# A change to a kernel

A Trainium2 kernel in Tile. Each change is traced through the code before it is run; then its result is given, and at the end why.

## The inputs

From the reference program:

~~~python
D_MODEL = 2048
BATCH = 1
SEQ = 512
DEPTH = 1
GRID_W = 64
CTX_LEN = 256
D_HGRN = 1024
HGRN_HEADS = 8
HGRN_HEAD_DIM = D_HGRN // HGRN_HEADS
CHUNK = 64
D_POOL = 512
POOL_WINDOWS = (2, 4, 8, 16)
POOL_GROUP = D_POOL // len(POOL_WINDOWS)
D_CONV = 512
D_FF = 5632
D_IN = 5 * D_HGRN + D_POOL + 3 * D_CONV
ALPHA = (2 * DEPTH) ** 0.25
BETA = (8 * DEPTH) ** -0.25
EPS = 1e-6
F_MIN = 1e-30
F32 = jnp.float32
kernel_name = 'hybrid_hgrn2_pool_shortconv_dit'
_first_inputs = setup_inputs
_narrow_inputs = setup_inputs
_drawn_inputs = setup_inputs
def setup_inputs(seed: int = 0):
    key = jax.random.key(seed)
    ks = iter(jax.random.split(key, 24))
    def nrm(shape, s):
        return s * jax.random.normal(next(ks), shape, F32)
    D = D_MODEL
    return {
        'x': nrm((BATCH, SEQ, D), 1.0),
        'c': nrm((BATCH, D), 1.0),
        'ctx': nrm((BATCH, CTX_LEN, D), 1.0),
        'c_ctx': nrm((D,), 1.0),
        'w_ada': nrm((DEPTH, D, 6 * D), 0.5 * D ** -0.5),
        'b_ada': nrm((DEPTH, 6 * D), 0.01),
        'w_in': nrm((DEPTH, D, D_IN), D ** -0.5),
        'lb_logits': nrm((2, DEPTH, D_HGRN), 0.5),
        'hgrn_norm_w': 1.0 + nrm((DEPTH, D_HGRN), 0.02),
        'pool_w': nrm((DEPTH, len(POOL_WINDOWS), POOL_GROUP, POOL_GROUP), POOL_GROUP ** -0.5),
        'pool_scale': 1.0 + nrm((DEPTH, D_POOL), 0.1),
        'conv_w': nrm((DEPTH, 3, D_CONV), 3 ** -0.5),
        'w_out': nrm((DEPTH, D, D), BETA * D ** -0.5),
        'ln1_g': 1.0 + nrm((DEPTH, D), 0.02),
        'ln1_b': nrm((DEPTH, D), 0.02),
        'w_up': nrm((DEPTH, D, 2 * D_FF), D ** -0.5),
        'ffn_conv_w': nrm((DEPTH, 3, D_FF), 3 ** -0.5),
        'ffn_conv_b': nrm((DEPTH, D_FF), 0.01),
        'w_down': nrm((DEPTH, D_FF, D), BETA * D_FF ** -0.5),
        'ln2_g': 1.0 + nrm((DEPTH, D), 0.02),
        'ln2_b': nrm((DEPTH, D), 0.02),
    }
def setup_inputs(seed=0):
    import zlib
    import numpy as np
    out = dict(_first_inputs(seed))
    spreads = {}
    factors = {'ctx': 29.852,
     'c_ctx': 8.0,
     'b_ada': 8.0,
     'hgrn_norm_w': 167.369,
     'pool_scale': 30.467,
     'ln1_g': 22.132,
     'ln1_b': 21.603,
     'ffn_conv_b': 200.0,
     'ln2_g': 23.742,
     'ln2_b': 24.108,
     'w_up': 3.088,
     'ffn_conv_w': 3.788,
     'w_down': 3.095}
    for name, (base, spread) in spreads.items():
        noise = np.random.default_rng([zlib.crc32(name.encode()), seed]).standard_normal(out[name].shape)
        drawn = base * np.exp(spread * noise) if base else spread * noise
        out[name] = jnp.asarray(drawn.astype(out[name].dtype))
    for name, factor in factors.items():
        out[name] = (out[name] * factor).astype(out[name].dtype)
    return out
def setup_inputs(seed=0):
    out = dict(_narrow_inputs(seed))
    wider = {'hgrn_norm_w': 3.13, 'pool_scale': 3.13, 'conv_w': 6.85, 'ln2_g': 3.21, 'ln2_b': 3.18}
    for name, times in wider.items():
        mean = out[name].mean()
        out[name] = (mean + times * (out[name] - mean)).astype(out[name].dtype)
    return out
def setup_inputs(seed=0):
    import zlib
    import numpy as np
    out = dict(_drawn_inputs(seed))
    spreads = {}
    factors = {}
    for name, (base, spread) in spreads.items():
        noise = np.random.default_rng([zlib.crc32(name.encode()), seed]).standard_normal(out[name].shape)
        drawn = base * np.exp(spread * noise) if base else spread * noise
        out[name] = jnp.asarray(drawn.astype(out[name].dtype))
    for name, factor in factors.items():
        out[name] = (out[name] * factor).astype(out[name].dtype)
    return out
~~~

## The kernel

This version passes the check below. Parts that the changes do not touch are left out, as marked.

~~~python
from contextlib import ExitStack
import numpy as np
import concourse.bass as bass
import concourse.tile as tile
from concourse import mybir
from concourse.masks import make_identity
F32 = mybir.dt.float32
F32R = mybir.dt.float32r
U8 = mybir.dt.uint8
AF = mybir.ActivationFunctionType
ALU = mybir.AluOpType
PSUM = bass.MemoryType.PSUM
P = 128
D = 2048
KT = D // P
L = 512
LC = 256
NTT = L // P
H = 8
DH = 1024
# ... lines 21 to 36 left out
NB, NU = 4, 2
def vw(ap, dims, off=0):
    return bass.AP(tensor=ap.tensor, offset=ap.offset + off,
                   ap=[list(ap.ap[0])] + [list(d) for d in dims])
def host_constants():
# ... lines 42 to 55 left out
    inv = np.zeros((P, 4, 64), np.float32)
    for g, w in enumerate(POOL_WINDOWS):
        cnt = np.minimum(t + w // 2, 64) - np.maximum(t - w // 2, 0)
        inv[:, g] = (1.0 / cnt.astype(np.float32))[None]
    return {"k_masks": masks, "k_sel": sel, "k_inv": inv}
class Kernel:
    def __init__(self, ctx, tc, I, out):
        self.tc, self.nc, self.I, self.out = tc, tc.nc, I, out
# ... lines 64 to 67 left out
        self.acts = ctx.enter_context(tc.tile_pool(name="acts", bufs=1, side="right"))
        self.dram = ctx.enter_context(tc.tile_pool(name="spill", bufs=1, space=bass.MemoryType.DRAM))
        self.ps = ctx.enter_context(tc.tile_pool(name="ps", bufs=1, space=PSUM))
        self.ahead = 0
    def mmbank(self, name, dt=F32):
        return self.ps.tile([P, 512], dt, name=name, tag="mm", bufs=5)
    def glbank(self, name):
        return self.ps.tile([P, 512], F32, name=name, tag="gl", bufs=3)
    def a2(self, name, dt=F32R, n=512):
        return self.acts.tile([P, n], dt, name=name, tag="a2", bufs=34)
    def wload(self, name, src, n, cols, split=True, lo_engine=None):
        nc = self.nc
        with self.tc.high_priority(offset=self.ahead):
            raw = self.wts.tile([P, n, cols], F32, name=f"wr_{name}", tag="wr", bufs=3)
# ... lines 82 to 84 left out
            hi = self.wts.tile([P, n, cols], F32R, name=f"wh_{name}", tag="wh", bufs=2)
            lo = self.wts.tile([P, n, cols], F32R, name=f"wl_{name}", tag="wl", bufs=2)
            nc.scalar.copy(out=hi, in_=raw)
# ... lines 88 to 90 left out
        mm = self.nc.tensor.matmul
        mm(out=out, lhsT=st[0], rhs=mv[0], start=start, stop=False)
        mm(out=out, lhsT=st[0], rhs=mv[1], start=False, stop=False)
        mm(out=out, lhsT=st[1], rhs=mv[0], start=False, stop=stop)
# ... lines 95 to 109 left out
    def setup(self):
        nc, I, pp = self.nc, self.I, self.persist
# ... lines 112 to 116 left out
        nc.scalar.copy(out=self.ones_r, in_=vw(self.ones[:, :], [[0, 4], [1, 32]]))
# ... lines 118 to 128 left out
        for _, a in parts:
# ... lines 130 to 139 left out
    def setup_columns1(self, pool):
        nc, I, pp = self.nc, self.I, self.persist
# ... lines 142 to 146 left out
        cc = vw(c2, [[1, 2 * KT]])
        sg = pool.tile([P, 2 * KT], F32, name="sg_c")
        nc.scalar.activation(out=sg, in_=cc, func=AF.Sigmoid)
        self.csil = pp.tile([P, 2 * KT], F32, name="csil")
        nc.vector.tensor_tensor(out=self.csil, in0=cc, in1=sg, op=ALU.mult)
# ... lines 152 to 156 left out
        nc, I, pp = self.nc, self.I, self.persist
# ... lines 158 to 164 left out
    def setup_columns3(self, pool):
        nc, I, pp = self.nc, self.I, self.persist
# ... lines 167 to 170 left out
        nc.vector.tensor_copy(out=self.masks, in_=mf)
        self.columns(pool, [("ffn_w0", f(I["ffn_conv_w"][0, 0])), ("ffn_w1", f(I["ffn_conv_w"][0, 1]))], "c")
        self.columns(pool, [("ffn_w2", f(I["ffn_conv_w"][0, 2]))], "d")
        lg = self.cols["lb"]
        e = pp.tile([P, 2 * H], F32, name="lb_e")
        mx = pool.tile([P, 2 * H], F32, name="lb_mx")
# ... lines 177 to 183 stand in the diff
        nc.vector.tensor_tensor(out=pr, in0=e, in1=s, op=ALU.mult)
        self.lb = pp.tile([P, 2 * H], F32, name="lb_lo")
        nc.vector.tensor_tensor(out=self.lb, in0=pr, in1=pr, op=ALU.subtract)
        self.oml = pp.tile([P, 2 * H], F32, name="lb_oml")
        nc.vector.tensor_scalar(out=self.oml, in0=self.lb, scalar1=-1.0, scalar2=1.0,
                                op0=ALU.mult, op1=ALU.add)
    def norm_in(self, src, tiles, rp, name):
        nc = self.nc
        for t, chunks in enumerate(tiles):
            st = rp.tile([P, 4, 6], F32, name=f"st_{name}{t}", tag="st", bufs=2)
            for q, xs in enumerate(chunks):
                nc.vector.bn_stats(out=st[:, q], in_=xs)
            mv = rp.tile([P, 2], F32, name=f"mv_{name}{t}", tag="mv", bufs=2)
            nc.vector.bn_aggr(out=mv, in_=st)
            r = self.rstd(rp, mv[:, 1:2], f"ln_{name}{t}", "ln")
            nmr = rp.tile([P, 1], F32, name=f"nmr_{name}{t}", tag="nmr", bufs=2)
# ... lines 200 to 206 left out
    def load_in(self, xp, rp):
        nc = self.nc
        last = xp.tile([P, NTT, 512], F32, name="x_last", tag="s0", bufs=1)
        self.xn = []
        for t in range(NTT):
            chunks = []
            for j in range(4):
                c = self.a2(f"xn_{t}_{j}", F32) if j < 3 else last[:, t]
                nc.sync.dma_start(out=c, in_=self.I["x"][0, t * P:(t + 1) * P, 512 * j:512 * j + 512])
                chunks.append(c)
            self.xn.append(chunks)
    def place_ctx(self, rp):
        self.cn = []
        for t in range(LC // P):
            self.cn.append([self.a2(f"cn_{t}_{j}", F32) if j < 1 else
                            rp.tile([P, 512], F32, name=f"cn_{t}_{j}", tag="hc", bufs=18) for j in range(4)])
    def ada_first(self, rp, k0, n):
# ... lines 224 to 227 left out
        for q in range(KT // kp):
            pieces = []
            for s in range(2):
                if n == 1:
                    raw = self.a2(f"ada_{k0}_{q}_{s}", F32).rearrange("p (k c) -> p k c", k=kp)
                else:
                    pool, tag = ((self.xp, "k"), (rp, "xn"))[s]
# ... lines 235 to 237 left out
                pieces.append(raw)
# ... lines 239 to 244 left out
        sb = rp.tile([P, nf], F32, name=f"adas_{k0}", tag="adas", bufs=1)
        nc.scalar.copy(out=sb, in_=pa[:, 0:nf])
        pc = self.glbank(f"adac_{k0}")
        for k in range(n):
            nc.tensor.matmul(out=pc[:, 4 * k:4 * k + 4], lhsT=sb[:, k * P:(k + 1) * P], rhs=self.sel[:, 0:4],
                             start=True, stop=True)
        m = self.mods1[:, 4 * k0:4 * (k0 + n)].rearrange("p (k j) -> p k j", j=4)
        pv = pc[:, 0:4 * n].rearrange("p (k j) -> p k j", j=4)
        bc = self.cols["b_ada"]
        nc.vector.tensor_tensor(out=m[:, :, 0:2], in0=pv[:, :, 0:2],
                                in1=vw(bc, [[1, n], [0, 2]], k0), op=ALU.add)
        nc.vector.scalar_tensor_tensor(out=m[:, :, 2:4], in0=pv[:, :, 2:4], scalar=1.0,
                                       in1=vw(bc, [[1, n], [0, 2]], KT + k0), op0=ALU.add, op1=ALU.add)
    def modulate1(self, xp, rp, k0, n):
        nc = self.nc
        m = lambda k, i: self.mods1[:, 4 * k + i:4 * k + i + 1]
        tmp = xp.tile([P, n, L], F32, name=f"tx_{k0}", tag="v", bufs=2)
        for e in range(n):
# ... lines 263 to 265 left out
            for t in range(NTT):
                nc.tensor.transpose(out=pt[:, t * P:(t + 1) * P], in_=self.xn[t][k // 4][:, fs], identity=self.ident)
            nc.vector.tensor_scalar(out=tmp[:, e], in0=pt, scalar1=m(k, 2), scalar2=m(k, 0), op0=ALU.mult, op1=ALU.add)
            h, l = self.a2(f"hxh_{k}"), self.a2(f"hxl_{k}")
            nc.scalar.copy(out=h, in_=tmp[:, e])
            (nc.vector if k0 < 2 else nc.gpsimd).tensor_tensor(out=l, in0=tmp[:, e], in1=h.bitcast(F32), op=ALU.subtract)
            self.hxh.append(h)
            self.hxl.append(l)
    def modulate1_ctx(self, rp, k0, n):
        nc = self.nc
        m = lambda k, i: self.mods1[:, 4 * k + i:4 * k + i + 1]
        tmp = rp.tile([P, n, LC], F32, name=f"tc_{k0}", tag="tc", bufs=1)
        pt = self.glbank(f"cT_{k0}")
        for e in range(n):
# ... lines 280 to 284 left out
            nc.scalar.activation(out=tmp[:, e], in_=ps, func=AF.Identity, scale=m(k, 3), bias=m(k, 1))
        h = rp.tile([P, n, LC], F32R, name=f"hch_{k0}", tag="hc", bufs=18)
        l = rp.tile([P, n, LC], F32R, name=f"hcl_{k0}", tag="hc", bufs=18)
        nc.scalar.copy(out=h, in_=tmp)
        nc.gpsimd.tensor_tensor(out=l, in0=tmp, in1=h.bitcast(F32), op=ALU.subtract)
        for e in range(n):
            self.hch.append(h[:, e])
            self.hcl.append(l[:, e])
    def proj_T(self, banks, wt, kts, hi, lo, first, last, shared=False):
        wh, wl = wt
        for j, k in enumerate(kts):
            for h in range(2):
                self.mm3(banks[h], (wh[:, j, h * P:(h + 1) * P], wl[:, j, h * P:(h + 1) * P]),
                         (hi[k], lo[k]),
                         start=(first and j == 0 and (h == 0 or not shared)),
                         stop=(last and j == len(kts) - 1 and (h == 1 or not shared)))
    def proj_N(self, banks, wt, kts, hi, lo, ntt, first, last):
        wh, wl = wt
        for j, k in enumerate(kts):
            for t in range(ntt):
                tk = slice(t * P, (t + 1) * P)
                self.mm3(banks[t // 2][:, (t % 2) * 256:(t % 2) * 256 + 256],
                         (hi[k][:, tk], lo[k][:, tk]), (wh[:, j, :], wl[:, j, :]),
                         start=(first and j == 0 and t % 2 == 0),
                         stop=(last and j == len(kts) - 1 and t % 2 == 1))
    def ramp(self, xp, rp):
        nc, w = self.nc, self.I["w_in"][0]
# ... lines 312 to 319 stand in the diff
            if first:
                nc.scalar.copy(out=dst, in_=src)
            else:
                nc.vector.tensor_tensor(out=dst, in0=src, in1=dst, op=ALU.add)
        def advance(k_end):
            while ada and ada[0][0] < k_end:
                k0, n = ada.pop(0)
                self.ada_first(rp, k0, n)
# ... lines 328 to 341 stand in the diff
        self.place_ctx(rp)
        for k in range(X_FIRST):
# ... lines 344 to 350 stand in the diff
                    nc.sync.dma_start(out=c, in_=self.I["ctx"][0, t * P:(t + 1) * P, 512 * j:512 * j + 512])
        self.norm_in(self.I["ctx"][0], self.cn, rp, "c")
        self.modulate1_ctx(rp, 0, X_FIRST)
        ada = [(sum(ADA_BLOCKS[:i]), n) for i, n in enumerate(ADA_BLOCKS)]
        ada = [b for b in ada if b[0] >= X_FIRST]
        k0 = 0
        for kb, nk in enumerate(K_BLOCKS):
            nxt = K_BLOCKS[kb + 1] if kb + 1 < len(K_BLOCKS) else 0
            kts = list(range(k0, k0 + nk))
            first = kb == 0
            if not first:
                advance(k0 + nk + nxt)
            self.ahead = 50 if first else AHEAD
            for ty in range(3):
                for p in range(4):
                    n = 4 // nk
# ... lines 367 to 374 stand in the diff
                        put(accV[p], b, first)
                    else:
                        self.proj_T([b[:, 0:LC], b[:, LC:512]], wt, kts, self.hch, self.hcl, True, True, shared=True)
                        put(accC[ty - 1][p], b, first)
            if first:
                advance(nk + nxt)
                self.setup_columns3(rp)
            k0 += nk
        self.S0 = xp.tile([P, 2, H, P], F32, name="S0", tag="s0", bufs=1)
        for p in range(4):
            for d in range(2):
                z = accC[d][p]
                kp = rp.tile([P, 2, 512], F32, name=f"ckp_{d}_{p}", tag="xn", bufs=2)
                k, pr = kp[:, 0], kp[:, 1]
                nc.scalar.activation(out=k, in_=z, func=AF.Sigmoid, scale=-1.0)
                nc.scalar.activation(out=z, in_=z, func=AF.Sigmoid)
                for h in range(2):
                    col = d * H + 2 * p + h
# ... lines 393 to 395 left out
                    if d == 0:
                        nc.vector.tensor_tensor_scan(
                            out=vw(pr, [[-1, LC - 1]], h * LC + LC - 1), data0=vw(z[:, :], [[-1, LC - 1]], h * LC + LC - 1),
                            data1=vw(self.zero[:, :], [[0, LC - 1]]), initial=1.0, op0=ALU.mult, op1=ALU.add)
                        ks = k[:, h * LC:h * LC + LC - 1]
                        nc.vector.tensor_tensor(out=ks, in0=ks, in1=pr[:, h * LC + 1:(h + 1) * LC], op=ALU.mult)
                    else:
                        nc.vector.tensor_tensor_scan(
                            out=pr[:, h * LC:h * LC + LC - 1], data0=z[:, h * LC:h * LC + LC - 1],
                            data1=vw(self.zero[:, :], [[0, LC - 1]]), initial=1.0, op0=ALU.mult, op1=ALU.add)
# ... lines 406 to 409 left out
                    nc.tensor.transpose(out=pt[:, i * P:(i + 1) * P], in_=k[:, i * P:(i + 1) * P], identity=self.ident)
                nc.scalar.copy(out=z, in_=pt)
                pst = self.glbank(f"cst_{d}_{p}")
                for h in range(2):
                    for i in range(2):
                        nc.tensor.matmul(out=pst[:, h * P:(h + 1) * P], lhsT=z[:, (2 * h + i) * P:(2 * h + i + 1) * P],
# ... lines 416 to 422 stand in the diff
                                op0=ALU.mult, op1=ALU.add)
        nc.vector.tensor_scalar(out=s, in0=s, scalar1=F_MIN, scalar2=None, op0=ALU.max)
    def gate_k(self, s, col):
        self.nc.scalar.activation(out=s, in_=s, func=AF.Copy, scale=self.oml[:, col:col + 1])
    def gates(self, zsrc, T, K, d, col):
        nc = self.nc
        nc.scalar.activation(out=K[:, d], in_=zsrc, func=AF.Sigmoid, scale=-1.0)
        nc.scalar.activation(out=T[:, 1 - d], in_=zsrc, func=AF.Sigmoid)
        self.gate_f(T[:, 1 - d], col)
        self.gate_k(K[:, d], col)
    def proj_x(self, name, c0, natural=False):
        w = self.I["w_in"][0]
        b = [self.mmbank(f"px_{name}_{i}") for i in range(2)]
        for q in range(4):
            wt = self.wload(f"x_{name}_{q}", w[512 * q:512 * q + 512, c0:c0 + 256], 4, 256)
            self.background()
            kts = list(range(4 * q, 4 * q + 4))
            if natural:
                self.proj_N(b, wt, kts, self.hxh, self.hxl, NTT, q == 0, q == 3)
# ... lines 442 to 487 stand in the diff
        A3 = A.rearrange("p (c t) -> p c t", c=4)
        Qa, Ka = Q[:, :, :], K[:, :, :]
        T2 = gp.tile([P, 2, L // 2], F32, name=f"T2_{hd}", tag="T2", bufs=2)
        cur, ts_, oth, tso = T[:, :, :], L, T2[:, :, :], L // 2
        n = L
        for li, m in enumerate(LEVELS):
            nb = L // (2 * m)
            kc = gp.tile([P, L], F32, name=f"kc_{hd}_{m}", tag="kc", bufs=2)
            nc.scalar.copy(out=vw(kc[:, :], [[2 * m, nb], [m, 2], [1, m]]),
                           in_=vw(Ka, [[2 * m, nb], [L + m, 2], [1, m]]))
            pl = self.glbank(f"lv_{hd}_{m}")
            for c in range(4):
                nc.tensor.matmul(out=pl[:, c * P:(c + 1) * P], lhsT=kc[:, c * P:(c + 1) * P],
                                 rhs=vw(Qa, [[2 * m, 64 // m], [L + m, 2], [1, m]], c * P), start=True, stop=True)
            if li == 0:
                nc.scalar.copy(out=A, in_=pl)
                kd = gp.tile([P, L], F32, name=f"kd_{hd}", tag="kc", bufs=2)
                nc.gpsimd.tensor_tensor(out=kd, in0=K[:, 0], in1=K[:, 1], op=ALU.add)
                pd = self.glbank(f"dg_{hd}")
                for c in range(4):
                    nc.tensor.matmul(out=pd[:, c * P:(c + 1) * P], lhsT=kd[:, c * P:(c + 1) * P],
                                     rhs=q[:, c * P:(c + 1) * P], start=True, stop=True)
                self.put_masked(A3, pd, 0)
            else:
                self.put_masked(A3, pl, li)
            qv = vw(Qa, [[2 * m, nb], [L + m, 2], [1, m]])
            nc.vector.tensor_tensor(out=qv, in0=qv, in1=vw(cur, [[2, nb], [ts_ - 1, 2], [0, m]], 1), op=ALU.mult)
            kf = vw(Ka, [[2 * m, nb], [1, m]])
            kb = vw(Ka, [[2 * m, nb], [1, m]], L + m)
            nc.gpsimd.tensor_tensor(out=kf, in0=kf, in1=vw(cur, [[2, nb], [0, m]], ts_ + 1), op=ALU.mult)
            nc.gpsimd.tensor_tensor(out=kb, in0=kb, in1=vw(cur, [[2, nb], [0, m]]), op=ALU.mult)
            nc.vector.tensor_tensor(out=vw(oth, [[tso, 2], [1, nb]]), in0=vw(cur, [[ts_, 2], [2, nb]]),
                                    in1=vw(cur, [[ts_, 2], [2, nb]], 1), op=ALU.mult)
# ... lines 521 to 525 left out
        for d in range(2):
            pk = self.glbank(f"kTp_{hd}_{d}")
            for i in range(3):
                nc.tensor.transpose(out=pk[:, i * P:(i + 1) * P], in_=K[:, d, (i + d) * P:(i + d + 1) * P],
                                    identity=self.ident)
            nc.scalar.copy(out=kT[:, d].rearrange("p a b -> p (a b)"), in_=pk[:, 0:3 * P])
            yield
            pu = self.glbank(f"U_{hd}_{d}")
            for i in range(3):
                nc.tensor.matmul(out=pu[:, i * P:(i + 1) * P], lhsT=kT[:, d, i], rhs=V[:, i + d], start=True, stop=True)
# ... lines 536 to 538 left out
            for i in order:
                c = i + d
                nc.vector.scalar_tensor_tensor(out=S[:, d, i], in0=prev, scalar=vw(cur, [[1, 1]], (1 - d) * ts_ + c),
# ... lines 542 to 546 left out
        for c in range(4):
            tk = slice(c * P, (c + 1) * P)
            nc.tensor.matmul(out=po[:, tk], lhsT=A[:, tk], rhs=V[:, c], start=True, stop=False)
            nc.tensor.matmul(out=po[:, tk], lhsT=Q[:, 1, tk], rhs=states[0][c], start=False, stop=False)
            nc.tensor.matmul(out=po[:, tk], lhsT=Q[:, 0, tk], rhs=states[1][c], start=False, stop=True)
        ss = gp.tile([P, 4], F32, name=f"ss_{hd}", tag="ss", bufs=2)
        on = gp.tile([P, L], F32, name=f"on_{hd}", tag="sig", bufs=1)
# ... lines 554 to 564 left out
        o = gp.tile([P, L], F32, name=f"ot_{hd}", tag="o", bufs=16)
        nc.vector.scalar_tensor_tensor(out=o, in0=pt, scalar=self.cols["norm_w"][:, hd:hd + 1], in1=gs,
                                       op0=ALU.mult, op1=ALU.mult)
        self.o[hd] = o
    def put_masked(self, A3, pl, i):
        self.nc.vector.copy_predicated(out=A3, mask=vw(self.masks[:, i], [[0, 4], [1, P]]),
                                       data=pl.rearrange("p (c t) -> p c t", c=4))
    def background(self):
        n, self.bg_calls = self.bg_calls, self.bg_calls + 1
        if self.steps:
            next(self.steps[0], None)
            if n < len(LEVELS) or n >= len(LEVELS) + TAIL_LAG:
                next(self.steps[1], None)
        self.bg_due += 3.0
        while self.bg_due >= 1.0:
            self.bg_due -= 1.0
            next(self.bg, None)
    def ada_rest(self, gp):
        nc, w = self.nc, self.I["w_ada"][0]
# ... lines 584 to 590 stand in the diff
                    rs = self.ada_sum(gp, *done)
                if done is not None and k == 9:
                    self.ada_columns(done[0], rs)
                    if g == 16:
                        return
                if g < 16:
                    raw = gp.tile([P, 512], F32, name=f"a2_{g}_{k}", tag="wa", bufs=6)
                    nc.sync.dma_start(out=raw, in_=w[k * P:(k + 1) * P, c0:c0 + 512])
                    if k == 0:
                        nc.vector.tensor_scalar(out=acc, in0=raw, scalar1=self.csil[:, 0:1], scalar2=None, op0=ALU.mult)
                    else:
                        nc.vector.scalar_tensor_tensor(out=acc, in0=raw, scalar=self.csil[:, k:k + 1], in1=acc,
                                                       op0=ALU.mult, op1=ALU.add)
                    yield
            done = (g, acc)
    def ada_sum(self, gp, g, acc):
        nc = self.nc
        pr = self.glbank(f"a2r_{g}")
        for i in range(4):
            nc.tensor.matmul(out=pr[32 * i:32 * i + 32, 0:P], lhsT=self.ones,
                             rhs=acc[:, i * P:(i + 1) * P], start=True, stop=True)
        rs = gp.tile([P, P], F32, name=f"a2s_{g}", tag="sqr", bufs=1)
        nc.scalar.copy(out=rs, in_=pr[:, 0:P])
        return rs
    def ada_columns(self, g, rs):
        nc = self.nc
        pc = self.glbank(f"a2c_{g}")
        nc.tensor.matmul(out=pc[:, 0:4], lhsT=rs, rhs=self.sel[:, 4:8], start=True, stop=True)
        dst = self.mods2[:, 4 * g:4 * g + 4]
        bc = self.cols["b_ada"][:, 2 * KT + 4 * g:2 * KT + 4 * g + 4]
        if g // 4 == 2:
            nc.vector.scalar_tensor_tensor(out=dst, in0=pc[:, 0:4], scalar=1.0, in1=bc, op0=ALU.add, op1=ALU.add)
        else:
            nc.vector.tensor_tensor(out=dst, in0=pc[:, 0:4], in1=bc, op=ALU.add)
    def row_prepare(self, name, base, j, dg=None):
        nc = self.nc
        if dg is None:
            dg = self.a2(f"dg_{name}_{j}", F32)
        dh, dl = self.a2(f"dh_{name}_{j}"), self.a2(f"dl_{name}_{j}")
# ... lines 630 to 633 left out
        nc.scalar.copy(out=dh, in_=dg)
        nc.vector.tensor_tensor(out=dl, in0=dg, in1=dh.bitcast(F32), op=ALU.subtract)
        return dh, dl
    def row_chunk(self, pool, name, j, parts, tag):
        nc = self.nc
        pb = self.glbank(f"row_{name}_{j}")
        nc.tensor.matmul(out=pb, lhsT=self.ones_r, rhs=parts[0], start=True, stop=False)
        nc.tensor.matmul(out=pb, lhsT=self.ones_r, rhs=parts[1], start=False, stop=True)
# ... lines 642 to 671 stand in the diff
                wlen -= s
                nc.vector.tensor_tensor(out=sums[:, :, 0:wlen], in0=src[:, :, 0:wlen], in1=src[:, :, s:s + wlen],
# ... lines 674 to 680 stand in the diff
            nc.tensor.matmul(out=py, lhsT=pw[:, g], rhs=dd.rearrange("p r t -> p (r t)"), start=True, stop=True)
            o = gp.tile([P, L], F32, name=f"op_{g}", tag="o", bufs=16)
            nc.scalar.activation(out=o, in_=py, func=AF.Copy, scale=self.cols["pool_scale"][:, g:g + 1])
            self.o[H + g] = o
    def conv(self, gp, p):
        nc = self.nc
# ... lines 687 to 697 stand in the diff
            n = 2 * p + i
            nc.vector.tensor_tensor(out=cg[i], in0=b[i], in1=cg[i], op=ALU.mult)
            y = gp.tile([P, L], F32, name=f"cy_{p}_{i}", tag="o", bufs=16)
            nc.scalar.activation(out=y, in_=cg[i], func=AF.Copy, scale=cw[:, 4 + n:5 + n])
            c3 = cg[i].rearrange("p (r t) -> p r t", t=64)
            y3 = y.rearrange("p (r t) -> p r t", t=64)
            nc.vector.scalar_tensor_tensor(out=y3[:, :, 1:64], in0=c3[:, :, 0:63], scalar=cw[:, n:n + 1],
                                           in1=y3[:, :, 1:64], op0=ALU.mult, op1=ALU.add)
            nc.vector.scalar_tensor_tensor(out=y3[:, :, 0:63], in0=c3[:, :, 1:64], scalar=cw[:, 8 + n:9 + n],
                                           in1=y3[:, :, 0:63], op0=ALU.mult, op1=ALU.add)
            ys.append(y)
        b = self.proj_x(f"cb{p}", base + 256 * p)
        for i in range(2):
            nc.vector.tensor_tensor(out=ys[i], in0=b[i], in1=ys[i], op=ALU.mult)
            self.o[H + 4 + 2 * p + i] = ys[i]
    def split_o(self):
        nc = self.nc
        self.oh, self.ol = [], []
        for k in range(KT):
            h, l = self.a2(f"oh_{k}"), self.a2(f"ol_{k}")
            nc.scalar.copy(out=h, in_=self.o[k])
            nc.vector.tensor_tensor(out=l, in0=self.o[k], in1=h.bitcast(F32), op=ALU.subtract)
            self.oh.append(h)
            self.ol.append(l)
    def out_half(self, cp, hf):
# ... lines 723 to 730 left out
        for j in range(4):
            b = [self.mmbank(f"wo_{hf}_{j}_{i}") for i in range(2)]
            for q in range(8):
# ... lines 734 to 736 left out
                wt = self.wload(f"wo_{hf}_{j}_{q}", w[256 * q:256 * q + 256, 512 * j:512 * j + 512], 2, 512)
                for jj in range(2):
                    k = 2 * q + jj
                    for i, t in enumerate(tts):
                        tk = slice(t * P, (t + 1) * P)
                        self.mm3(b[i], (self.oh[k][:, tk], self.ol[k][:, tk]), (wt[0][:, jj], wt[1][:, jj]),
                                 start=(k == 0), stop=(k == KT - 1))
            g1 = self.row_chunk(cp, f"g1_{hf}", j, parts, ("rb", 1))
            for i, t in enumerate(tts):
                tmp = cp.tile([P, 512], F32, name=f"wt_{hf}_{j}_{i}", tag="rc", bufs=2)
                nc.vector.tensor_tensor(out=tmp, in0=b[i], in1=g1, op=ALU.mult)
                yc = self.y[t][:, j]
                nc.vector.scalar_tensor_tensor(out=yc, in0=yc, scalar=ALPHA, in1=tmp, op0=ALU.mult, op1=ALU.add)
                nc.vector.bn_stats(out=stats[t][:, j], in_=yc)
        return stats
    def norm_mid(self, cp, hx, hf, stats):
        nc, I = self.nc, self.I
# ... lines 754 to 760 left out
        for j in range(4):
            rows = []
            for nm in ("ln1_g", "ln1_b"):
# ... lines 764 to 766 left out
                rows.append(rt)
# ... lines 768 to 778 left out
        for j in (0, 2, 1, 3):
            xns = []
            for t in tts:
# ... lines 782 to 785 left out
                xns.append(xn)
            for kk in range(2):
# ... lines 788 to 793 left out
                tmp = cp.tile([P, 512], F32, name=f"m2_{hf}_{k2}", tag="mt", bufs=10)
                for e in range(2):
                    k = 2 * k2 + e
                    nc.scalar.activation(out=tmp[:, e * 256:(e + 1) * 256], in_=pt[:, e * 256:(e + 1) * 256],
# ... lines 798 to 802 left out
                nc.scalar.copy(out=hh, in_=tmp)
                nc.vector.tensor_tensor(out=hl, in0=tmp, in1=hh.bitcast(F32), op=ALU.subtract)
                self.h2[hf][k2] = (hh, hl)
                raw[k2] = tmp
        return raw
    def combine(self, cp, raw, k2s):
        nc = self.nc
        tt = nc.vector.tensor_tensor
        for k2 in k2s:
# ... lines 812 to 819 left out
            for nm, src in (("S1", a21), ("S3", a11), ("S2", a22), ("S4", a12)):
                h, l = self.a2(f"{nm}h_{k2}"), self.a2(f"{nm}l_{k2}")
                nc.scalar.copy(out=h, in_=src)
# ... lines 823 to 839 left out
    def up_half(self, cp, p, hf):
# ... lines 841 to 854 left out
        for i in range(2):
# ... lines 856 to 860 left out
            nc.scalar.activation(out=s, in_=c, func=AF.Sigmoid)
# ... lines 862 to 864 left out
    def parts(self, ww, name, src, n):
        nc = self.nc
        H = ww.tile([P, 7 * NU * P], F32R, name=f"H_{name}", tag="H", bufs=3)
        Lw = ww.tile([P, 7 * NU * P], F32R, name=f"L_{name}", tag="L", bufs=3)
        nc.scalar.copy(out=H[:, 0:n], in_=src)
        nc.vector.tensor_tensor(out=Lw[:, 0:n], in0=src, in1=H[:, 0:n].bitcast(F32), op=ALU.subtract)
        return H, Lw
    def weights7(self, ww, name, src, c0):
        nc = self.nc
        tt = nc.vector.tensor_tensor
        with self.tc.high_priority(offset=AHEAD):
            W = ww.tile([P, NB, 7, P], F32, name=f"W_{name}", tag="W", bufs=2)
# ... lines 877 to 879 left out
            pair = lambda a, b: vw(W[:, 0, 0, :], [[7 * P, NB], [(b - a) * P, 2], [1, P]], a * P)
# ... lines 881 to 887 left out
    def up_block(self, ww, ep, name, src):
# ... lines 889 to 893 left out
        slot = {1: 2, 2: 0, 3: 1, 4: 6, 5: 4, 6: 5, 7: 3}
        for q in range(8 // NB):
            for u, (H, Lw) in enumerate(self.weights7(ww, f"{name}_{q}", src, q * NB)):
                for pr in (1, 2, 3, 7, 5, 6, 4):
                    for c in range(NU):
# ... lines 899 to 904 left out
                        self.mm3(place[pr], (H[:, ws], Lw[:, ws]), (x[0][:, es], x[1][:, es]),
# ... lines 906 to 909 left out
        two = lambda i, j: vw(Z[:, 0, :], [[(j - i) * 256, 2], [1, 256]], i * 256)
        half = lambda b: b.rearrange("p (a t) -> p a t", a=2)
        nc.scalar.copy(out=a, in_=place[1])
        tt(out=two(0, 4), in0=half(X[1]), in1=vw(a[:, :], [[0, 2], [1, 256]]), op=ALU.add)
        tt(out=Z[:, 5], in0=place[7], in1=Z[:, 4], op=ALU.add)
        tt(out=two(2, 3), in0=vw(X[2][:, :], [[0, 2], [1, 256]]), in1=two(4, 5), op=ALU.add)
        tt(out=two(2, 1), in0=half(X[3]), in1=two(2, 5), op=ALU.add)
        return [Z[:, 2 * i:2 * i + 2].rearrange("p a t -> p (a t)") for i in range(2)]
    def up_pair(self, ww, ep, hx, p):
# ... lines 919 to 921 left out
        for i in range(2):
# ... lines 923 to 926 left out
            nc.scalar.activation(out=s, in_=c, func=AF.Sigmoid)
            nc.vector.tensor_tensor(out=c, in0=c, in1=s, op=ALU.mult)
            cs.append(c)
# ... lines 930 to 934 left out
    def down_load(self, dn):
        nc = self.nc
        self.y, self.g2 = {}, []
        for t in range(NTT):
            self.y[t] = dn.tile([P, 4, 512], F32, name=f"y2_{t}", tag="y", bufs=4)
        for j in range(4):
            r = dn.tile([P, 512], F32, name=f"g2_{j}")
            nc.sync.dma_start(out=r, in_=self.g2_d[0:1, 512 * j:512 * j + 512].broadcast_to((P, 512)))
            self.g2.append(r)
            for t in range(NTT):
                nc.sync.dma_start(out=self.y[t][:, j], in_=self.y_d[t][:, j])
    def load_h(self, dn, f):
        nc = self.nc
        with self.tc.high_priority(offset=AHEAD):
            raw = self.a2(f"hr_{f}", F32)
# ... lines 950 to 953 left out
            else:
                hh, hl = self.a2(f"hh_{f}"), self.a2(f"hl_{f}")
            nc.scalar.copy(out=hh, in_=raw)
            nc.vector.tensor_tensor(out=hl, in0=raw, in1=hh.bitcast(F32), op=ALU.subtract)
            self.h[f] = (hh, hl)
    def acc_y(self, dn, t, j, bank, first):
        nc = self.nc
        tmp = dn.tile([P, 512], F32, name=f"yt_{t}_{j}", tag="yt", bufs=2)
        nc.vector.tensor_tensor(out=tmp, in0=bank, in1=self.g2[j], op=ALU.mult)
        yc = self.y[t][:, j]
        if first:
            nc.vector.scalar_tensor_tensor(out=yc, in0=yc, scalar=ALPHA, in1=tmp, op0=ALU.mult, op1=ALU.add)
        else:
            nc.vector.tensor_tensor(out=yc, in0=yc, in1=tmp, op=ALU.add)
    def weights_down(self, ww, name, pieces):
        nc = self.nc
        with self.tc.high_priority(offset=AHEAD):
            n = sum(m for _, m in pieces)
            W = ww.tile([P, 7, 512], F32, name=f"W_{name}", tag="W", bufs=2)
            o = 0
            for src, m in pieces:
                nc.sync.dma_start(out=W[:, o:o + m], in_=src.rearrange("(k p) c -> p k c", p=P))
                o += m
            out = []
            for a in range(0, n, 3):
                m = min(3, n - a)
                H, Lw = self.parts(ww, f"{name}_{a}", W[:, a:a + m].rearrange("p k c -> p (k c)"), 512 * m)
                out += [(H[:, 512 * i:512 * i + 512], Lw[:, 512 * i:512 * i + 512]) for i in range(m)]
        return out
    def down(self, ww, dn, f0, n, first):
# ... lines 984 to 986 left out
        if first:
            self.down_load(dn)
        for j in range(4):
            banks = self.banks4(f"dn_{f0}_{j}")
            for q0 in range(0, n, 6):
                m = min(6, n - q0)
                r0 = (f0 + q0) * P
                wt = self.weights_down(ww, f"dn_{f0}_{j}_{q0}", [(w[r0:r0 + m * P, 512 * j:512 * j + 512], m)])
                for jj in range(m):
                    f = f0 + q0 + jj
                    for t in range(NTT):
                        tk = slice(t * P, (t + 1) * P)
                        self.mm3(banks[t], (self.h[f][0][:, tk], self.h[f][1][:, tk]), wt[jj],
                                 start=(f == f0), stop=(f == f0 + n - 1))
            for t in range(NTT):
                self.acc_y(dn, t, j, banks[t], first)
    def finish(self, ww, cp, f0, n):
        nc, I, w = self.nc, self.I, self.I["w_down"][0]
# ... lines 1005 to 1007 left out
        wt = self.weights_down(ww, "rs_0", [cols(0), cols(1)])
        with self.tc.high_priority(offset=AHEAD):
            W = ww.tile([P, 7, 512], F32, name="W_rs_1", tag="W", bufs=2)
            R = ww.tile([P, 7, 512], F32R, name="R_rs_1", tag="W", bufs=2)
            for i, j in enumerate((3, 2)):
                nc.sync.dma_start(out=W[:, i * n:(i + 1) * n], in_=cols(j)[0].rearrange("(k p) c -> p k c", p=P))
            nc.scalar.copy(out=R[:, 0:n], in_=W[:, 0:n])
            nc.vector.tensor_tensor(out=R[:, n:2 * n], in0=W[:, 0:n], in1=R[:, 0:n].bitcast(F32), op=ALU.subtract)
            H, Lw = self.parts(ww, "rs_2", W[:, n:2 * n].rearrange("p k c -> p (k c)"), 512 * n)
        res = {(f0 + i, j): wt[j * n + i] for i in range(n) for j in range(2)}
        for i in range(n):
            res[f0 + i, 2] = (H[:, 512 * i:512 * i + 512], Lw[:, 512 * i:512 * i + 512])
            res[f0 + i, 3] = (R[:, i], R[:, n + i])
        rows = {}
        for nm in ("ln2_g", "ln2_b"):
            for j in range(4):
                if j % 2 == 0:
                    rp = cp.tile([P, 2, 512], F32, name=f"{nm}_{j}", tag="hb", bufs=9)
                rt = rp[:, j % 2]
                nc.sync.dma_start(out=rt, in_=I[nm][0:1, 512 * j:512 * j + 512].broadcast_to((P, 512)))
                rows[nm, j] = rt
        for t in range(NTT):
            tk = slice(t * P, (t + 1) * P)
            st = cp.tile([P, 4, 6], F32, name=f"st3_{t}", tag="st", bufs=4)
            for j in range(4):
                bank = self.mmbank(f"fin_{t}_{j}")
# ... lines 1034 to 1043 left out
            pooled = (3, 2, 1) if t < NTT - 1 else (3,)
# ... lines 1045 to 1053 left out
    def run(self):
# ... lines 1055 to 1058 left out
        self.h_d = [self.dram.tile([P, L], F32, name=f"h_d{f}") for f in range(NFF)]
        self.y_d = [self.dram.tile([P, 4, 512], F32, name=f"y_d{t}") for t in range(NTT)]
        self.g2_d = self.dram.tile([1, D], F32, name="g2_d")
        self.y, self.h2, self.S, self.h = {}, ({}, {}), {}, {}
        self.upc = 0
        with tc.tile_pool(name="wts", bufs=1, side="right") as self.wts:
            with tc.tile_pool(name="xp", bufs=1) as xp:
                self.xp = xp
                with tc.tile_pool(name="rp", bufs=1) as rp:
# ... lines 1068 to 1078 stand in the diff
                    self.split_o()
            hctx = ExitStack()
            hx = hctx.enter_context(tc.tile_pool(name="hx", bufs=1))
            with tc.tile_pool(name="cp", bufs=1) as cp:
                st0 = self.out_half(cp, 0)
                self.norm_mid(cp, hx, 0, st0)
# ... lines 1085 to 1092 left out
        with tc.tile_pool(name="ww", bufs=1, side="right") as ww:
            with tc.tile_pool(name="ep", bufs=1) as ep:
# ... lines 1095 to 1097 left out
            with tc.tile_pool(name="dn", bufs=1) as dn:
# ... lines 1099 to 1103 left out
_INS = ['x', 'c', 'ctx', 'c_ctx', 'w_ada', 'b_ada', 'w_in', 'lb_logits', 'hgrn_norm_w', 'pool_w',
# ... lines 1105 to 1109 left out
def kernel(**inputs):
# ... lines 1111 to 1119 left out
    out = nc.dram_tensor("out_0_dram", (1, L, D), F32, kind="ExternalOutput").ap()
# ... lines 1121 to 1124 left out
~~~

## The check

Each version is built for the chip and then run in the instruction-level simulator with its race detector on. The run must end, and the outputs must be finite and agree with the reference within bounds. A version can fail by a data race, a semaphore race, a deadlock, NaN or inf, wrong values, a read of memory that it has not written, or a refusal by the build. The simulator fills memory that was never written with NaN and refuses most reads of bytes that still belong to an earlier tile. Tile gives a tile its slot at its first write; tiles of one tag take their slots in the order in which the code first writes them, while other ready work may be reordered; a deadlock over slots is found when the kernel is built.

## Change 1, to the kernel above

~~~diff
--- before.py
+++ after.py
@@ -177,7 +177,7 @@
         nc.vector.tensor_copy(out=mx, in_=lg)
         nc.vector.tensor_tensor(out=e, in0=lg, in1=mx, op=ALU.subtract)
         nc.scalar.activation(out=e, in_=e, func=AF.Exp)
-        s = pool.tile([P, 2 * H], F32, name="lb_s")
+        s = mx
         nc.vector.tensor_copy(out=s, in_=e)
         nc.vector.reciprocal(out=s, in_=s)
         pr = pool.tile([P, 2 * H], F32, name="lb_p")
@@ -312,8 +312,8 @@
         self.mods1 = rp.tile([P, KT * 4], F32, name="mods1")
         self.hxh, self.hxl, self.hch, self.hcl = [], [], [], []
         self.norm_in(self.I["x"][0], self.xn, rp, "x")
-        T0 = [xp.tile([P, 2, L], F32, name=f"T_{h}", tag="t", bufs=2) for h in range(2)]
-        V0 = xp.tile([P, NTT, 256], F32, name="v_0", tag="v", bufs=2)
+        Tx = [[xp.tile([P, 2, L], F32, name=f"T_{2 * p + h}", tag="t", bufs=4) for h in range(2)] for p in range(2)]
+        Vx = [xp.tile([P, NTT, 256], F32, name=f"v_{p}", tag="vx", bufs=2) for p in range(2)]
         accC = [[rp.tile([P, 512], F32, name=f"accC_{d}_{p}") for p in range(4)] for d in range(2)]
         accV = [rp.tile([P, 512], F32, name=f"accV_{p}") for p in range(4)]
         def put(dst, src, first):
@@ -328,14 +328,15 @@
                 for k in range(k0, k0 + n, 2):
                     self.modulate1(xp, rp, k, min(2, n))
                     self.modulate1_ctx(rp, k, min(2, n))
-        def unit_x(ty, wt, kts, first):
-            b = [self.mmbank(f"rx_{kts[0]}_{ty}_{i}") for i in range(2)]
+        def unit_x(ty, p, wt, kts, first):
+            b = [self.mmbank(f"rx_{kts[0]}_{ty}_{p}_{i}") for i in range(2)]
             if ty == 0:
                 self.proj_N(b, wt, kts, self.hxh, self.hxl, NTT, True, True)
             else:
                 self.proj_T(b, wt, kts, self.hxh, self.hxl, True, True)
             for i in range(2):
-                put(V0[:, 2 * i:2 * i + 2].rearrange("p a b -> p (a b)") if ty == 0 else T0[i][:, 2 - ty], b[i], first)
+                put(Vx[p][:, 2 * i:2 * i + 2].rearrange("p a b -> p (a b)") if ty == 0 else Tx[p][i][:, 2 - ty],
+                    b[i], first)
         def piece(name, ty, p, k0, nk, n=1):
             c0 = DH * (1 + ty) + 256 * p
             return self.wload(f"r{name}_{ty}_{p}", w[k0 * P:(k0 + nk) * P, c0:c0 + 256 * n], nk, 256 * n)
@@ -344,7 +345,7 @@
             self.ada_first(rp, k, 1)
             self.modulate1(xp, rp, k, 1)
             for ty in range(3):
-                unit_x(ty, piece(f"x_{k}", ty, 0, k, 1), [k], k == 0)
+                unit_x(ty, 0, piece(f"x_{k}", ty, 0, k, 1), [k], k == 0)
         with self.tc.high_priority(offset=CTX_AHEAD):
             for t, chunks in enumerate(self.cn):
                 for j, c in enumerate(chunks):
@@ -367,8 +368,8 @@
                     if p % n == 0:
                         wp = piece(f"_{kb}", ty, p, k0, nk, n)
                     wt = [t[:, :, p % n * 256:(p % n + 1) * 256] for t in wp]
-                    if p == 0 and not first:
-                        unit_x(ty, wt, kts, False)
+                    if p == 1 or (p == 0 and not first):
+                        unit_x(ty, p, wt, kts, first)
                     b = self.mmbank(f"rc_{kb}_{ty}_{p}")
                     if ty == 0:
                         self.proj_N([b], wt, kts, self.hch, self.hcl, LC // P, True, True)
@@ -416,7 +417,7 @@
                                          rhs=accV[p][:, i * 256 + h * P:i * 256 + (h + 1) * P],
                                          start=(i == 0), stop=(i == 1))
                 nc.scalar.copy(out=self.S0[:, d, 2 * p:2 * p + 2].rearrange("p a b -> p (a b)"), in_=pst[:, 0:256])
-        return T0, V0
+        return Tx, Vx
     def gate_f(self, s, col):
         nc = self.nc
         nc.vector.tensor_scalar(out=s, in0=s, scalar1=self.oml[:, col:col + 1], scalar2=self.lb[:, col:col + 1],
@@ -442,46 +443,45 @@
             else:
                 self.proj_T(b, wt, kts, self.hxh, self.hxl, q == 0, q == 3)
         return b
-    def heads(self, xp, gp, T0, V0):
-        nc = self.nc
-        for p in range(4):
-            qs, Qs, gs = [], [], []
-            b = self.proj_x(f"q{p}", 256 * p)
+    def pair(self, xp, gp, p, Tx, Vx):
+        nc = self.nc
+        qs, Qs, gs = [], [], []
+        b = self.proj_x(f"q{p}", 256 * p)
+        for h in range(2):
+            sg = gp.tile([P, L], F32, name=f"sq_{p}_{h}", tag="sig", bufs=1)
+            nc.scalar.activation(out=sg, in_=b[h], func=AF.Sigmoid)
+            q = gp.tile([P, L], F32, name=f"q_{p}_{h}", tag="o", bufs=16)
+            nc.vector.tensor_tensor(out=q, in0=b[h], in1=sg, op=ALU.mult)
+            qs.append(q)
+        if p < 2:
+            T, V = Tx[p], Vx[p]
+        else:
+            V = xp.tile([P, NTT, 256], F32, name=f"v_{p}", tag="v", bufs=2)
+            b = self.proj_x(f"v{p}", DH + 256 * p, natural=True)
+            for i in range(2):
+                nc.scalar.copy(out=V[:, 2 * i:2 * i + 2].rearrange("p a b -> p (a b)"), in_=b[i])
+        b = self.proj_x(f"g{p}", 4 * DH + 256 * p)
+        for h in range(2):
+            g = gp.tile([P, L], F32, name=f"g_{p}_{h}", tag="o", bufs=16)
+            nc.scalar.activation(out=g, in_=b[h], func=AF.Sigmoid)
+            nc.vector.tensor_tensor(out=g, in0=b[h], in1=g, op=ALU.mult)
+            gs.append(g)
+        if p >= 2:
+            T = [xp.tile([P, 2, L], F32, name=f"T_{2 * p + h}", tag="t", bufs=4) for h in range(2)]
+        K = [xp.tile([P, 2, L], F32, name=f"K_{2 * p + h}", tag="k", bufs=2) for h in range(2)]
+        for d in range(2):
+            zs = [t[:, 1 - d] for t in T]
+            if p >= 2:
+                zs = self.proj_x(f"f{d}{p}", DH * (2 + d) + 256 * p)
             for h in range(2):
-                sg = gp.tile([P, L], F32, name=f"sq_{p}_{h}", tag="sig", bufs=1)
-                nc.scalar.activation(out=sg, in_=b[h], func=AF.Sigmoid)
-                q = gp.tile([P, L], F32, name=f"q_{p}_{h}", tag="o", bufs=16)
-                nc.vector.tensor_tensor(out=q, in0=b[h], in1=sg, op=ALU.mult)
-                qs.append(q)
-            if p == 0:
-                T, V = T0, V0
-            else:
-                V = xp.tile([P, NTT, 256], F32, name=f"v_{p}", tag="v", bufs=2)
-                b = self.proj_x(f"v{p}", DH + 256 * p, natural=True)
-                for i in range(2):
-                    nc.scalar.copy(out=V[:, 2 * i:2 * i + 2].rearrange("p a b -> p (a b)"), in_=b[i])
-            b = self.proj_x(f"g{p}", 4 * DH + 256 * p)
-            for h in range(2):
-                g = gp.tile([P, L], F32, name=f"g_{p}_{h}", tag="o", bufs=16)
-                nc.scalar.activation(out=g, in_=b[h], func=AF.Sigmoid)
-                nc.vector.tensor_tensor(out=g, in0=b[h], in1=g, op=ALU.mult)
-                gs.append(g)
-            if p > 0:
-                T = [xp.tile([P, 2, L], F32, name=f"T_{2 * p + h}", tag="t", bufs=2) for h in range(2)]
-            K = [xp.tile([P, 2, L], F32, name=f"K_{2 * p + h}", tag="k", bufs=2) for h in range(2)]
-            for d in range(2):
-                zs = [t[:, 1 - d] for t in T]
-                if p > 0:
-                    zs = self.proj_x(f"f{d}{p}", DH * (2 + d) + 256 * p)
-                for h in range(2):
-                    self.gates(zs[h], T[h], K[h], d, d * H + 2 * p + h)
-            for h in range(2):
-                Q = gp.tile([P, 2, L], F32, name=f"Q_{p}_{h}", tag="Q", bufs=2)
-                nc.vector.tensor_tensor(out=Q, in0=vw(qs[h][:, :], [[0, 2], [1, L]]), in1=T[h], op=ALU.mult)
-                Qs.append(Q)
-            self.steps = [self.gla(gp, 2 * p + h, qs[h], Qs[h], K[h], T[h], V[:, :, h * P:(h + 1) * P], gs[h])
-                          for h in range(2)]
-            self.bg_calls = 0
+                self.gates(zs[h], T[h], K[h], d, d * H + 2 * p + h)
+        for h in range(2):
+            Q = gp.tile([P, 2, L], F32, name=f"Q_{p}_{h}", tag="Q", bufs=2)
+            nc.vector.tensor_tensor(out=Q, in0=vw(qs[h][:, :], [[0, 2], [1, L]]), in1=T[h], op=ALU.mult)
+            Qs.append(Q)
+        self.steps = [self.gla(gp, 2 * p + h, qs[h], Qs[h], K[h], T[h], V[:, :, h * P:(h + 1) * P], gs[h])
+                      for h in range(2)]
+        self.bg_calls = 0
     def gla(self, gp, hd, q, Q, K, T, V, gs):
         nc = self.nc
         A = gp.tile([P, L], F32, name=f"A_{hd}", tag="A", bufs=2)
@@ -584,7 +584,7 @@
         done = None
         for g in range(17):
             if g < 16:
-                acc = gp.tile([P, 512], F32, name=f"aacc_{g}", tag="aacc", bufs=2)
+                acc = self.a2(f"aacc_{g}", F32)
                 c0 = 2 * D + 512 * g
             for k in range(KT):
                 if done is not None and k == 5:
@@ -642,30 +642,29 @@
         t = pool.tile([P, 512], F32, name=f"rowt_{name}_{j}", tag=tag[0], bufs=tag[1])
         nc.scalar.copy(out=t, in_=pb)
         return t
-    def local(self, gp):
+    def local_setup(self, gp):
         nc, I = self.nc, self.I
-        pw = gp.tile([P, 4, P], F32, name="pool_w", tag="pw", bufs=1)
+        pc = self.xp.tile([P, NTT, 256], F32, name="pool_c", tag="vx", bufs=2)
+        self.pw = pw = vw(pc[:, 0, :], [[P, 4], [1, P]])
         nc.sync.dma_start(out=pw, in_=I["pool_w"][0].rearrange("g p q -> p g q"))
-        inv = gp.tile([P, 4, 64], F32, name="inv", tag="inv", bufs=1)
+        self.inv = inv = vw(pc[:, 0, :], [[64, 4], [1, 64]], 512)
         nc.sync.dma_start(out=inv, in_=I["k_inv"])
-        self.conv(gp, 0)
-        self.pool(gp, 0, pw, inv)
-        self.pool(gp, 1, pw, inv)
-        self.conv(gp, 1)
-    def pool(self, gp, p, pw, inv):
-        nc = self.nc
+    def pool(self, gp, p):
+        nc, pw, inv = self.nc, self.pw, self.inv
         R = L // 64
         b = self.proj_x(f"pool{p}", 5 * DH + 256 * p)
         for i in range(2):
             g = 2 * p + i
             win = POOL_WINDOWS[g]
             W = 64 + win
-            pad = gp.tile([P, R, W], F32, name=f"pad_{g}", tag="Q", bufs=2)
+            pad = self.xp.tile([P, 2, L], F32, name=f"pad_{g}", tag="t", bufs=4)
+            pad = vw(pad[:, 0, :], [[W, R], [1, W]])
             nc.gpsimd.memset(pad, 0.0)
             nc.vector.tensor_copy(out=pad[:, :, win // 2:win // 2 + 64],
                                   in_=b[i].rearrange("p (r t) -> p r t", t=64))
             src, s = pad, 1
-            tmp = gp.tile([P, R, W], F32, name=f"win_{g}", tag="Q", bufs=2)
+            tmp = self.xp.tile([P, 2, L], F32, name=f"win_{g}", tag="t", bufs=4)
+            tmp = vw(tmp[:, 0, :], [[W, R], [1, W]])
             sums = tmp
             wlen = W
             while s < win:
@@ -674,7 +673,8 @@
                                         op=ALU.add)
                 src = sums
                 s *= 2
-            dd = gp.tile([P, R, 64], F32, name=f"pd_{g}", tag="pd", bufs=2)
+            dt = self.xp.tile([P, NTT, 256], F32, name=f"pd_{g}", tag="v", bufs=2)
+            dd = vw(dt[:, 0, :], [[64, R], [1, 64]])
             nc.vector.tensor_tensor(out=dd, in0=sums[:, :, 0:64], in1=vw(inv[:, g], [[0, R], [1, 64]]), op=ALU.mult)
             nc.vector.tensor_tensor(out=dd, in0=dd, in1=pad[:, :, win // 2:win // 2 + 64], op=ALU.subtract)
             py = self.glbank(f"py_{g}")
@@ -687,11 +687,10 @@
         cw = self.cols["conv_w"]
         base = 5 * DH + 512
         b = self.proj_x(f"cg{p}", base + 512 + 256 * p)
-        cg = []
+        ct = self.xp.tile([P, NTT, 256], F32, name=f"cg_{p}", tag="v", bufs=2)
+        cg = [ct[:, 2 * i:2 * i + 2].rearrange("p a t -> p (a t)") for i in range(2)]
         for i in range(2):
-            t = self.a2(f"cg_{p}_{i}", F32)
-            nc.scalar.copy(out=t, in_=b[i])
-            cg.append(t)
+            nc.scalar.copy(out=cg[i], in_=b[i])
         b = self.proj_x(f"ch{p}", base + 1024 + 256 * p)
         ys = []
         for i in range(2):
@@ -1068,11 +1067,17 @@
                     self.setup_columns1(rp)
                     self.load_in(xp, rp)
                     self.setup_columns2(rp)
-                    T0, V0 = self.ramp(xp, rp)
+                    Tx, Vx = self.ramp(xp, rp)
                 with tc.tile_pool(name="gp", bufs=1) as gp:
                     self.bg, self.bg_due, self.steps, self.bg_calls = self.ada_rest(gp), 0.0, [], 0
-                    self.heads(xp, gp, T0, V0)
-                    self.local(gp)
+                    for p in (0, 2, 3):
+                        self.pair(xp, gp, p, Tx, Vx)
+                    self.local_setup(gp)
+                    self.conv(gp, 0)
+                    self.pair(xp, gp, 1, Tx, Vx)
+                    self.pool(gp, 0)
+                    self.pool(gp, 1)
+                    self.conv(gp, 1)
                     for st in (self.bg, *self.steps):
                         for _ in st:
                             pass
~~~

### Trace

1. Hunks, in order.
- Softmax columns: `s = mx` replaces the 64-byte tile `lb_s`.
- `ramp`: `Tx` holds four tiles on tag "t" (bufs 2 to 4); `Vx` holds two on a new tag "vx"; V0 leaves tag "v".
- `unit_x` gains `p`; at `p == 1` it also runs in every K block.
- `heads` becomes `pair`; pairs 0 and 1 use precomputed T and V, pairs 2 and 3 project theirs.
- `ada_rest`: `acc` moves from gp to tag "a2".
- `local` is split: pw and inv share `pool_c` on "vx"; pad and win go to "t"; pd and cg go to "v".
- `run`: pairs 0, 2, 3, setup, conv 0, pair 1, pool 0, pool 1, conv 1, drain.

2. `s = mx`. Is mx read after being overwritten? Its one reader is `in0=lg, in1=mx`, issued before `tensor_copy(out=s, in_=e)`. Afterwards only s is used, in `in0=e, in1=s`. The overwrite is a tracked dependency on one tile.

3. `unit_x` for pair 1 at kb = 0. `kts = range(0, nk)` and `first=True`, so the copy covers k = 0..nk-1. Do hxh and hxl exist for these? The X_FIRST loop calls `modulate1` for each k before this, and for ctx `modulate1_ctx(rp, 0, X_FIRST)` must cover the same kts. Pair 0 skips kb = 0 because its X_FIRST units already did those k. Later blocks add with `first=False` for both pairs. The piece's columns are `DH*(1+ty)+256*p`, sliced by `p % n`, matching the ctx use of the same weights. For ty 1 and 2, `Tx[p][i][:, 2 - ty]` fills index 1 (f0) and index 0 (f1); `pair` reads `t[:, 1 - d]`, so d = 0 gets index 1. That agrees. PSUM takes two "mm" banks plus one for ctx, of five.

4. Generator accounting. `self.steps` is replaced at each pair's end, and any unfinished gla would be dropped. Pair 2 makes q, v, g, f0, f1 = 20 background calls for heads 0 and 1; pair 3 makes 20 for heads 4 and 5. Heads 6 and 7 get conv 0 (cg, ch, cb = 12) plus pair 1's q and g (8) = 20, the count each pair had before. Heads 2 and 3 get pool 4 + 4 and conv 12, and then the drain. No work is lost by count.

5. Background ada: total calls 8+20+20+12+8+8+12 = 88, times 3 is 264 advances against 256 yields plus one; the drain also covers a shortfall.

6. "a2", 34 slots: hxh and hxl hold 32. `acc` of g and `done` of g-1 hold two; aacc_{g-1} is last read in `ada_sum` at k = 5 of g, and aacc_{g+1} is written at k = 0 of g+1. The old cg tiles have left this tag. `split_o` comes after the drain. The tag fits exactly.

7. "t", four slots: T_0..T_3 are written in the ramp. T_4 and T_5 take the slots of T_0 and T_1; T_6 and T_7 follow; T_2 and T_3 stay live for pair 1. pad_0 and win_0 come after pair 1, when heads 6 and 7 have been emitted whole. pad_1 and win_1 wait on pad_0 and win_0, whose readers are earlier. No cycle.

8. "vx": v_0, v_1, then pool_c after pair 3, when heads 0 and 1 are done. "v": the ramp's tx tiles, v_2, v_3, then cg_0 (v_2 is done during pair 3), then pd_0..3 and cg_1. While v_3 is live cg_0 needs just one slot. K_2 and K_3 are first written 20 calls into heads 6 and 7, later than the 16 of other pairs.

9. Views. pad: R·W at most 8·80 = 640 of 1024 elements, so it crosses `pad[:, 0, :]` but stays inside the same tile row. The memset covers every element read from pad; win is read only below wlen after being written. pw uses elements 0..511 and inv 512..767 of 1024. dd uses 512, and step 64 merges in `p r t -> p (r t)`. cg[i] is 512 contiguous elements. Later dims stay inside one partition, which agrees with the Trainium skill's SBUF page (dim 0 alone gives partitions). The GpSimd memset stays in SBUF; `pw[:, g]` is SBUF for TensorE.

10. "o", 16 slots, is the tight one because pair 1 now runs late. At conv 1's cy_1 tiles, the finals are ot 0,1,4,5,6,7 (6), op (4), cy_0 (2) = 12. q_1 has been freed, since q's last read is at level 0. g_1_0 and g_1_1 are live until ot_2 and ot_3. If both ot are emitted before cy_1: 12 + 2 g + ot_2 = 15, g_1_0 goes, then ot_3 makes 15, g_1_1 goes, 14, and cy_1 makes 16. If ot_3 came after cy_1: 12 + ot_2 + g_1_1 + 2 cy = 16, and ot_3 would find no slot until `split_o` reads one of the finals.

11. Which order holds? cy_1 is first written after 16 calls (pool 8, cg 4, ch 4). T2 halves L/2 down to four chunks of 128, so levels m = 1..64 give seven yields if each level yields. The printed tail has two yields, after each kT. On those alone head 3 ends at about 10 + TAIL_LAG calls, before 16 for a lag up to 6. TAIL_LAG and the yields in lines 521 to 525, 536 to 546 and 554 to 564 are left out, so the printed lines show no failure here, but the margin is not visible.

12. Earlier "o" peak: in pair 1's g, ot 0,1,4,5 (4), q_3 and g_3 freed, cy_0 (2), q_1 (2), g_1 (2), ot_6 and ot_7 (2) = 12. Fits.

13. Space: xp grows by 8 KiB for "t" and 8 for "vx"; gp loses aacc 4, pw 2, inv 1, pd 4. Printed tags in the gp phase of the passing kernel: acts 68, wts 28, xp 32, gp about 77.5 with kT and S at least 6 more, about 211.5 KiB, already beyond 208. So the limit there must be above that, and the scratch setting is in left-out lines. The new ramp sums to at least 68+28+48+68 = 212 KiB plus small tiles; the gp phase to about 216.5. Against 224 KiB this can fit. Persist and parts of rp and gp are unprinted, so no full total can be formed.

14. Weighing. Arithmetic, indices and generator counts close. The open risks are the "o" slots for ot_3 against cy_1 (step 10) and SBUF space (a refusal). The riskiest new access is pair 1's late output tile, closed on printed lines by the 16 background calls ahead of cy_1. The forecast is a pass, with deadlock the leading alternative.

Verdict before the run: it passes the check (chance of passing: 70 in 100).

### Result

The version passed the check. It also gave the right result on a Trainium2 chip.

## Why change 1 passed

A near version deadlocked:

~~~text
DeadlockException: Deadlock detected!
Tile pad_0_8150 (needed by I-8151, InstMemset from kernel.py::661) is waiting for a slot of tag 'Q' of pool 'gp' (bufs=2); all of that tag's slots are held by Q_1_0_7864, Q_1_1_7866.
Tile kc_2_32_8249 (needed by I-8250, InstTensorCopy from kernel.py::496) is waiting for a slot of tag 'kc' of pool 'gp' (bufs=2); all of that tag's slots are held by kc_2_16_8183, kc_3_16_8195.
[cut]
~~~

From that version to this one:

~~~diff
--- before.py
+++ after.py
@@ -658,10 +658,12 @@
             win = POOL_WINDOWS[g]
             W = 64 + win
-            pad = gp.tile([P, R, W], F32, name=f"pad_{g}", tag="Q", bufs=2)
+            pad = self.xp.tile([P, 2, L], F32, name=f"pad_{g}", tag="t", bufs=4)
+            pad = vw(pad[:, 0, :], [[W, R], [1, W]])
             nc.gpsimd.memset(pad, 0.0)
             nc.vector.tensor_copy(out=pad[:, :, win // 2:win // 2 + 64],
                                   in_=b[i].rearrange("p (r t) -> p r t", t=64))
             src, s = pad, 1
-            tmp = gp.tile([P, R, W], F32, name=f"win_{g}", tag="Q", bufs=2)
+            tmp = self.xp.tile([P, 2, L], F32, name=f"win_{g}", tag="t", bufs=4)
+            tmp = vw(tmp[:, 0, :], [[W, R], [1, W]])
             sums = tmp
             wlen = W
~~~

The weakest place is `pool(gp, 0)`, which now follows `pair(1)` directly. `pair(1)` only creates the generators for heads 2 and 3. `proj_x` for pool 0 then makes four `background()` calls, so `pad_0` comes while their levels from m = 16 on are still unwritten: `kc_2_16_8183` is numbered after `pad_0_8150`.

In the near version `pad` and `tmp` shared tag "Q" of `gp` with `bufs=2`. The message names `Q_1_0_7864` and `Q_1_1_7866` as holders. Later levels and the `po` matmuls still read both, and they are emitted after `pad_0`. By the printed code the cycle closes through tag "gl": `py_0` needs `dd` and so `pad_0`, and tiles of one tag are first written in code order, so the later `lv` banks must wait for `py_0`. The matmuls that read `kc_2_16` and `kc_3_16` write those banks, so both keep their slots and `kc_2_32_8249` waits.

This version puts both on `tag="t", bufs=4`. `T_2` and `T_3` hold two slots. The other two were last used by `T_6` and `T_7`, whose heads had 12 calls in conv 0 and 8 in pair 1's q and g, and their readers precede `pad_0`. Its wait therefore ends on earlier work.

In the passing kernel conv 0 stood between the last pair and pool 0, giving 16 calls before `pad_0`. The rule comes from the message and the check's text: a slot wait must not depend on instructions emitted behind it that themselves wait for its write.

The trace in hindsight. The forecast was right. Step 7 decided it: `pad_0` and `win_0` get slots whose heads were "emitted whole". It did not consider the old tag "Q".

One false step: step 4 says 20 is "the count each pair had before". Heads 6 and 7 had 12 + 4 + 4 + 12 = 32 calls before the drain.

Recounted and right: 88 calls, 264 advances against 256 yields, 34 "a2" slots, 16 "o" tiles at `cy_1`.

Steps 10 and 11 left `ot_3` against `cy_1` open, resting on `TAIL_LAG` and unseen yields; the pass settles it. Step 14's "closed on printed lines" overstates this, since those lines are left out. Step 13's space doubt, with rp, gp and persist partly unprinted, is settled by the build and the chip run.

To carry over. When generator-driven work is moved next to code that shares its two-slot tag, count the background calls before the new first write and check that the last readers of the holders whose slots it needs are emitted before it or do not wait for it.
